# A change to a kernel

A Trainium2 kernel in raw Bass. Each change is traced through the code before it is run; then its result is given, and at the end why.

## The inputs

From the reference program:

~~~python
D_MODEL = 1024
BATCH = 1
SEQ = 256
DEPTH = 2
CHUNK = 64
Q_BLOCK = 128
HEAD_DIM = 64
N_HEADS_TOTAL = D_MODEL // HEAD_DIM
N_HEADS_B = N_HEADS_TOTAL // 4
N_HEADS_A = (N_HEADS_TOTAL - N_HEADS_B) // 2
N_HEADS_C = N_HEADS_TOTAL - N_HEADS_A - N_HEADS_B
DIFF_QK_DIM = HEAD_DIM // 2
DIFF_V_DIM = HEAD_DIM
WIDTH_A = N_HEADS_A * HEAD_DIM
WIDTH_B = N_HEADS_B * DIFF_V_DIM
WIDTH_C = N_HEADS_C * HEAD_DIM
B_QK_WIDTH = N_HEADS_B * 2 * DIFF_QK_DIM
D_MIX = WIDTH_A + WIDTH_B + WIDTH_C
IN_COLS = 3 * WIDTH_A + 2 * B_QK_WIDTH + WIDTH_B + 3 * WIDTH_C
LEFT_CHUNKS = 8
BAND = (LEFT_CHUNKS + 1) * CHUNK
REL_CLIP = 128
D_FF = 2816
NORM_EPS = 1e-6
NEG_INF = -1e30
FFN_RESIDUAL_WEIGHT = 0.5
MEM_LEN = 256
NSA_HEADS = 8
NSA_GROUPS = 2
NSA_HEAD_DIM = 64
CMP_BLOCK = 32
CMP_STRIDE = 16
CMP_HIDDEN = 4 * NSA_HEAD_DIM
SEL_BLOCK = 64
N_SEL = 16
WINDOW = 512
NSA_QBLOCK = 64
FORCE_SCORE = 1e4
GLA_HEADS = 4
GLA_HEAD_DK = 64
GLA_HEAD_DV = 128
GLA_RANK = 16
GLA_TAU = 16.0
def setup_inputs(seed=0):
    out = dict(first_inputs(seed))
    for name, value in second_inputs(seed + 1).items():
        if name != "x":
            out[name + "_2"] = value
    return out
def setup_inputs(seed=0):
    import zlib
    import numpy as np
    out = dict(_drawn_inputs(seed))
    spreads = {}
    factors = {'diff_lambda_q1': 3.687,
     'diff_lambda_k1': 8.0,
     'mem_2': 2.956,
     'ln_mix_2': 8.0,
     'b_merge_2': 8.0,
     'nsa_q_norm_2': 8.0,
     'nsa_k_norm_2': 8.0,
     'cmp_pe_2': 30.772,
     'gla_b_gate_2': 8.0,
     'gla_norm_2': 8.0,
     'mem_norm_2': 8.0,
     'mem_w_kv_2': 2.824,
     'mem_q_norm_2': 8.0,
     'mem_k_norm_2': 8.0,
     'ln_mlp_2': 5.934}
    for name, (base, spread) in spreads.items():
        noise = np.random.default_rng([zlib.crc32(name.encode()), seed]).standard_normal(out[name].shape)
        drawn = base * np.exp(spread * noise) if base else spread * noise
        out[name] = jnp.asarray(drawn.astype(out[name].dtype))
    for name, factor in factors.items():
        out[name] = (out[name] * factor).astype(out[name].dtype)
    return out
~~~

## The kernel

This version passes the check below. Parts that the changes do not touch are left out, as marked.

~~~python
import math
from collections import Counter
from contextlib import ExitStack
from dataclasses import dataclass
from typing import Any
import numpy as np
import concourse.bass as bass
from concourse import mybir
F32 = mybir.dt.float32
F32R = mybir.dt.float32r
I32 = mybir.dt.int32
ALU = mybir.AluOpType
ACT = mybir.ActivationFunctionType
AX = mybir.AxisListType
P = 128
S = 256
MT = S // P
D = 1024
KD = D // P
L = 2
EPS = 1e-6
BIG = 1e30
HUGE = 3e38
PIECE = 1024
RING = 4
AHEAD = 3
D_FF = 2816
FFN_STRIPS = D_FF // 256
# ... lines 29 to 34 left out
MLP_STRIPS = 4096 // 512
N_CMP = 15
PIECES2 = 2 * 4 + 13 * 4 + 8 + 12 + KD + MLP_STRIPS * 8
PIECES = L * (PIECES1 + PIECES2)
LEVELS = (128, 64, 32, 16, 8, 4, 2, 1)
SCORE, TURNED, OUT = (4, 5), 6, 7
SEG = ((0, P), (P, S))
BLOCKS = (0, P, 2 * P)
HEAD_COL = {"stick": QKV_C, "band": QKV_A}
# ... lines 44 to 48 left out
    def between(n=1):
        for _ in range(n):
            if work:
                order.append(work.pop(0))
    diff = [("qk", "diff")] + [("unit", "diff", t) for t in range(10)] + [("diff_norm", i) for i in range(3)]
    stick = [("qk", "stick")] + [("unit", "stick", t) for t in range(8)]
    band = [("qk", "band")] + [("unit", "band", t) for t in range(8)]
# ... lines 56 to 64 left out
    ready = lambda: sum(s in order for s in (("diff_norm", 2),)) + sum(
        ("unit", k, t) in order for k in ("stick", "band") for t in (3, 5, 7))
# ... lines 67 to 77 left out
    def between(n=1):
        for _ in range(n):
            if work:
                order.append(work.pop(0))
# ... lines 82 to 157 left out
def f32(a):
    return a.bitcast(F32)
def flat(a):
    return a.rearrange("p a b -> p (a b)")
# ... lines 162 to 190 left out
        hi=sb("hi", [P, RING, PIECE], F32R),
        lo=sb("lo", [P, RING, PIECE], F32R),
        x=sb("x", [P, MT, D]),
        h_hi=sb("h_hi", [P, KD, S], F32R),
        h_lo=sb("h_lo", [P, KD, S], F32R),
# ... lines 196 to 198 left out
        memkv=sb("memkv", [P, MT, 1024]),
# ... lines 200 to 206 left out
        psum=stack.enter_context(nc.psum_tensor("psum", [P, 8, 512], F32)),
# ... lines 208 to 216 left out
        self.ident = consts[:, 0:128]
# ... lines 218 to 229 left out
        self.work_post = tiles(big[:, 4096:6144])
        self.x_cells = (cell(2), cell(2), cell(2))
        self.scale = self.x_cells[2]
        self.f_cells = (cell(2), cell(2), cell(2), cell(2))
        self.eps = cell(1)
        self.inv_freq = cell(8)
        self.pre1 = special[:, 1024:1048].rearrange("p (i k) -> p i k", i=3)
        self.pre2 = special[:, 5536:5560].rearrange("p (i k) -> p i k", i=3)
# ... lines 238 to 244 left out
        self.post = [big[:, 6144 + 1024 * i:7168 + 1024 * i] for i in range(3)]
        self.band = big[:, 9216:10752].rearrange("p (h k) -> p h k", h=NA)
        self.alibi = special[:, 0:1024].rearrange("p (h k) -> p h k", h=NB)
        self.lam_in = special[:, 1056:1184].rearrange("p (i k) -> p i k", i=4)
        self.lam_c = special[:, 1184:1186]
        self.subln = special[:, 1216:1280]
        self.lam_t = special[:, 1280:1312]
# ... lines 252 to 254 left out
        self.lams = cell(8)
# ... lines 256 to 280 left out
        self.merged = self.merge[:, :, 2 * D:3 * D]
# ... lines 282 to 326 left out
        slot = c % RING
        if c >= RING:
            sp.wait_ge(sem["lo"], c - RING + 1)
        sp.dma_start(M.raw[:, slot, :], M.T["stream"][c]).then_inc(landed[slot], 16)
def pool_program(M, sem):
    pool = M.nc.gpsimd
    for c in range(PIECES):
        slot = c % RING
        pool.wait_ge(sem["hi"], c + 1)
        pool.tensor_tensor(M.lo[:, slot, :], M.raw[:, slot, :], f32(M.hi[:, slot, :]),
                           ALU.subtract).then_inc(sem["lo"], 1)
def pe_program(M, V, sem):
    pe, psum, hi, lo = M.nc.tensor, M.psum, M.hi, M.lo
    h_hi, h_lo, y_hi, y_lo, soft, qT, kT = M.h_hi, M.h_lo, M.y_hi, M.y_lo, M.soft, M.qT, M.kT
    n = Counter()
    free = {0: None, 1: None, "turned": None, "out": None}
    def nxt(name, k=1):
        n[name] += k
        return n[name]
    def wait_free(bank):
        if free[bank]:
            pe.wait_ge(sem[free[bank][0]], free[bank][1])
    def product(out, lhs_hi, lhs_lo, rhs_hi, rhs_lo, start, stop):
        pe.matmul(out, lhs_hi, rhs_hi, start=start, stop=False)
        pe.matmul(out, lhs_hi, rhs_lo, start=False, stop=False)
        return pe.matmul(out, lhs_lo, rhs_hi, start=False, stop=stop)
    def strip_piece(c, j, a_hi, a_lo, bank, feats=None):
# ... lines 354 to 360 stand in the diff
                w = slice(i * 512, i * 512 + 512)
                t = product(psum[:, bank + m, :], a_hi[:, k, m * P:m * P + P], a_lo[:, k, m * P:m * P + P],
                            hi[:, slot, w], lo[:, slot, w], k == 0, k == KD - 1)
        t.then_inc(sem["used"], 1)
    def rows_tile(c, m, kt, a_hi, a_lo, bank, start, stop):
        slot = c % RING
        for i in range(2):
            w = slice(i * 512, i * 512 + 512)
            t = product(psum[:, bank + 2 * m + i, :], a_hi[:, kt, m * P:m * P + P], a_lo[:, kt, m * P:m * P + P],
                        hi[:, slot, w], lo[:, slot, w], start, stop)
        return t
    def rows(c, kt, a_hi, a_lo, bank, start, stop=False):
        pe.wait_ge(sem["lo"], c + 1)
        for m in range(MT):
            t = rows_tile(c, m, kt, a_hi, a_lo, bank, start, stop)
        t.then_inc(sem["used"], 1)
    def last_rows(c, kt, n_kt, a_hi, a_lo, bank):
        for m in range(MT):
            for i in range(n_kt):
                if m == 0:
                    pe.wait_ge(sem["lo"], c + i + 1)
                t = rows_tile(c + i, m, kt + i, a_hi, a_lo, bank, False, i == n_kt - 1)
                if m:
# ... lines 384 to 413 stand in the diff
                for m in range(MT):
# ... lines 415 to 421 stand in the diff
            project(c, s)
            pe.wait_ge(sem["ylo"], s)
            for i in range(kts):
                rows(c + 4 + i, i, y_hi, y_lo, 4, s == n0 + 1 and i == 0)
            turn(s)
            c += 4 + kts
        pe.wait_ge(sem["ylo"], n0 + strips)
        last_rows(c, 0, kts, y_hi, y_lo, 4)
        return c + kts
    def turn_qk(kind):
        for col_n, (src, col, _, _) in enumerate(V.qk_jobs(kind, M)):
# ... lines 433 to 452 left out
    def causal_score(slot, q, k, ready):
        pe.wait_ge(sem["qk"], ready)
        wait_free(slot)
        bank = SCORE[slot]
# ... lines 457 to 463 stand in the diff
            keys = (m + 1) * P
# ... lines 465 to 510 left out
        for step in mix1_order():
            what = step[0]
            if what == "strip":
# ... lines 514 to 520 stand in the diff
                turn_qk(step[1])
                turned_qk[step[1]] = n["qk"]
            elif what == "unit":
                kind, t = step[1:]
                units = 8 if kind == "diff" else 6
                if t < units:
# ... lines 527 to 530 left out
                    else:
                        half = slice(64 * (t % 2), 64 * (t % 2) + 64)
# ... lines 533 to 556 left out
            elif what == "rows":
# ... lines 558 to 562 left out
                rows(c0 + 24 + i, kt, y_hi, y_lo, 0, i == 0)
            elif what == "last_rows":
# ... lines 565 to 571 stand in the diff
            strip_c[i] = at
            at += 8 if name == "cmp" else 4
        branch_c = {2: at, 1: at + 4, 0: at + 8}
# ... lines 575 to 737 left out
        for step in mix2_order():
            what = step[0]
            if what == "strip":
# ... lines 741 to 743 left out
                    evicted(i)
# ... lines 745 to 756 stand in the diff
                    evicted(9)
                    pe.wait_ge(sem["wlo"], 2 * layer + 2)
                cc = strip_c[9] + 4 * kv + j
                pe.wait_ge(sem["lo"], cc + 1)
# ... lines 761 to 766 left out
                t.then_inc(sem["used"], 1)
# ... lines 768 to 815 left out
            elif what == "rows":
# ... lines 817 to 820 left out
                if b == 1 and i == 0:
                    pe.wait_ge(sem["branch"], 4 * layer + 2)
                if b == 0 and i == 0:
                    pe.wait_ge(sem["branch"], 4 * layer + 4)
                pe.wait_ge(sem["y2lo"], 10 * layer + Y2_EVENT[4 * b + i])
                rows(branch_c[b] + i, 4 * b + i, y_hi, y_lo, 0, i == 0, i == 3)
# ... lines 827 to 853 stand in the diff
    y_hi, soft = M.y_hi, M.soft
    n = Counter()
    pturn = {0: None, 1: None}
    def nxt(name, k=1):
        n[name] += k
        return n[name]
    def own(instruction):
        instruction.then_inc(sem["act"], 1)
        act.wait_ge(sem["act"], nxt("act"))
    def load(target, source, name="par", **how):
        act.dma_start(target, source, **how).then_inc(sem[name], 16)
# ... lines 865 to 872 stand in the diff
            act.wait_ge(sem["used"], c - RING + 1)
        act.activation(M.hi[:, slot, :], M.raw[:, slot, :], ACT.Copy).then_inc(sem["hi"], 1)
    def rsqrt(cells):
# ... lines 876 to 878 left out
        act.activation(y, t, ACT.Exp, scale=-0.5).then_inc(sem["guess"], 1)
        return nxt("rstd")
    def row_scale(src, scratch, cells):
        for m in range(MT):
# ... lines 883 to 921 stand in the diff
        act_s = V.work_act[:, :, 0:width]
        def project(c, s):
            for j in range(4):
                round_piece(c + j + AHEAD)
            act.wait_ge(sem["used"], c + 4)
            if s == n0:
                act.wait_ge(sem["rstd"], rstd)
            if s:
                act.wait_ge(sem["prod"], s)
            for m in range(MT):
                t = act.activation(act_s[:, m, :], psum[:, m, 0:width], ACT.Silu if gated else ACT.Relu,
                                   scale=V.scale[:, m:m + 1])
            t.then_inc(sem["silu"], 1)
        def turn(c, s):
            act.wait_ge(sem["turned"], s + 1)
            act.wait_ge(sem["used"], c)
            act.activation(flat(y_hi[:, 0:kts, :]), flat(psum[:, 2:2 + kts // 2, :]), ACT.Copy).then_inc(sem["yhi"], 1)
        project(c, n0)
        c += 4
        turn(c, n0)
        for s in range(n0 + 1, n0 + strips):
            project(c, s)
            for i in range(kts):
                round_piece(c + 4 + i + AHEAD)
            c += 4 + kts
# ... lines 947 to 954 stand in the diff
            act.activation(target, psum[:, SCORE[i % 2], 0:S], ACT.Copy, scale=scale).then_inc(sem["qk"], 1)
    def exponentials(slot, segments):
        prob = soft[:, slot, 0, :]
        mn, total = V.stat[slot][0:2]
        for i, (col, width) in enumerate(segments):
            w = slice(col, col + width)
            act.wait_ge(sem["mn"], nxt("mn"))
            t = act.activation(prob[:, w], prob[:, w], ACT.Exp, scale=-1.0, bias=mn[:, i:i + 1],
                               accum_out=total[:, i:i + 1])
        t.then_inc(sem["exp"], 1)
    def high_part(out, src, done, name, scale=1.0):
        act.wait_ge(sem[done[0]], done[1])
        act.activation(out, src, ACT.Copy, scale=scale).then_inc(sem[name], 1)
    def take(dst, bank, y, done):
        for m in range(MT):
# ... lines 970 to 977 stand in the diff
# ... lines 978 to 983 left out
        for step in mix1_order():
# ... lines 985 to 990 stand in the diff
                act.wait_ge(sem["rstd"], rstd)
                take(V.z1[:, :, i * 512:i * 512 + 512], 2, V.scale, f"z{i}")
            elif what == "qk":
                turn_qk(step[1])
            elif what == "unit":
# ... lines 996 to 1014 left out
                if kind == "stick" and 0 <= t - 1 < units:
                    w = soft[:, (t - 1) % 2, 1, 0:384]
                    act.wait_ge(sem["logw"], nxt("logw"))
                    act.activation(w, w, ACT.Exp).then_inc(sem["w"], 1)
            elif what == "diff_norm" and step[1] == 0:
                rsqrt(V.ob_cells)
            elif what == "diff_norm" and step[1] == 2:
                high_part(flat(y_hi[:, 3:5, :]), psum[:, TURNED, :], ("obt", layer + 1), "y1hi")
# ... lines 1023 to 1030 stand in the diff
        for i, name in enumerate(names):
            strip_c[i] = at
            at += 8 if name == "cmp" else 4
        branch_c = {2: at, 1: at + 4, 0: at + 8}
        m_rstd = 0
        def squares(src, scratch, ss):
            for m in range(MT):
                for h in range(4):
                    t = act.activation(scratch[:, m, P * h:P * h + P], src[:, m, P * h:P * h + P], ACT.Square,
                                       accum_out=ss[:, 4 * m + h:4 * m + h + 1])
            t.then_inc(sem["ss"], 1)
# ... lines 1042 to 1070 left out
                t.then_inc(sem["ss"], 1)
# ... lines 1072 to 1076 left out
        for step in mix2_order():
# ... lines 1078 to 1088 left out
                    act.wait_ge(sem["used"], strip_c[i] + 4)
                    act.wait_ge(sem["rstd"], max(rstd, m_rstd))
                    take(V.dests[name], 2 * (i % 2), V.m_cells[2] if name == "mk" else V.scale, "z_" + name)
                elif name == "gr":
                    act.wait_ge(sem["used"], strip_c[i] + 4)
# ... lines 1094 to 1165 left out
            elif what == "branch":
# ... lines 1167 to 1180 stand in the diff
        load(M.special[:, 0:1024], T["special1"])
        load(V.lam_in, T["lams"][layer].partition_broadcast(P))
# ... lines 1183 to 1206 left out
    for c in range(AHEAD):
        round_piece(c)
    act.wait_ge(sem["angles"], 1)
# ... lines 1210 to 1246 stand in the diff
    dve, psum, x = M.nc.vector, M.psum, M.x
# ... lines 1248 to 1251 left out
    def nxt(name, k=1):
        n[name] += k
        return n[name]
# ... lines 1255 to 1257 left out
    def own(instruction):
        instruction.then_inc(sem["dve"], 1)
        dve.wait_ge(sem["dve"], nxt("dve"))
# ... lines 1261 to 1266 left out
        dve.tensor_tensor(y, y, t, ALU.mult).then_inc(sem["rstd"], 1)
        return nxt("rstd")
    def root(cells, width):
        ss = cells[0]
# ... lines 1271 to 1305 stand in the diff
        act_s, prod_s = V.work_act[:, :, 0:width], V.work_prod[:, :, 0:width]
        for s in range(n0, n0 + strips):
            dve.wait_ge(sem["silu"], s + 1)
            if s:
                dve.wait_ge(sem["turned"], s)
            if s == n0:
                dve.wait_ge(sem["rstd"], rstd)
            if gated:
                for m in range(MT):
                    t = dve.scalar_tensor_tensor(prod_s[:, m, :], psum[:, m, width:2 * width], V.scale[:, m:m + 1],
                                                 act_s[:, m, :], ALU.mult, ALU.mult)
            else:
                t = dve.tensor_tensor(prod_s, act_s, act_s, ALU.mult)
            t.then_inc(sem["prod"], 1)
            dve.wait_ge(sem["yhi"], s + 1)
            dve.tensor_tensor(flat(y_lo[:, 0:kts, :]), flat(psum[:, 2:2 + kts // 2, :]), f32(flat(y_hi[:, 0:kts, :])),
                              ALU.subtract).then_inc(sem["ylo"], 1)
            if once and s == n0:
                once()
# ... lines 1325 to 1336 stand in the diff
    def minima(slot, tables, segments):
# ... lines 1338 to 1359 left out
    def take(dst, bank, y, done):
        for m in range(MT):
# ... lines 1362 to 1376 stand in the diff
        def score(kind, u):
# ... lines 1378 to 1443 left out
                dve.wait_ge(sem["rstd"], n["ob"])
# ... lines 1445 to 1449 left out
        for step in mix1_order():
            what = step[0]
            if what == "take" and step[1] % 2 == 0:
                i = step[1]
# ... lines 1454 to 1459 stand in the diff
                if t < units:
# ... lines 1461 to 1467 left out
                if kind == "stick" and 0 <= t - 1 < units:
                    late(t - 1)
# ... lines 1470 to 1478 stand in the diff
        dve.tensor_tensor(tmps[1], x2, sin, ALU.mult)
# ... lines 1480 to 1483 left out
    def mix2(layer, c0, rstd):
        names = STRIPS2
        strip_c, at = {}, c0
# ... lines 1487 to 1489 left out
        branch_c = {2: at, 1: at + 4, 0: at + 8}
        m_rstd = 0
        merges = 0
        done = {}
# ... lines 1494 to 1527 left out
                dve.wait_ge(sem["rstd"], done["prep"])
# ... lines 1529 to 1547 left out
                dve.wait_ge(sem["ss"], nxt("ss"))
                done["mq"] = root(V.cells8, P)
            elif i == 1:
                dve.wait_ge(sem["ss"], nxt("ss"))
# ... lines 1552 to 1554 left out
                dve.wait_ge(sem["rstd"], done["mk"])
# ... lines 1556 to 1566 left out
                dve.wait_ge(sem["rstd"], done["mq"])
# ... lines 1568 to 1598 left out
                dve.wait_ge(sem["ss"], nxt("ss"))
                done["gla"] = root(V.cells8, P)
            elif i == 3:
                dve.wait_ge(sem["rstd"], done["gla"])
# ... lines 1603 to 1679 left out
                dve.wait_ge(sem["rstd"], r)
# ... lines 1681 to 1729 left out
        def nsa_unit(t):
# ... lines 1731 to 1748 left out
            elif t < NSA_UNITS:
# ... lines 1750 to 1763 stand in the diff
                features(V.pre2[:, 2, :], y_hi, y_lo, (4, 5, 6, 7))
                dve.wait_ge(sem["ss"], nxt("ss"))
                m_rstd = root(V.m_cells, D)
            elif what == "take":
                i = step[1]
                name = names[i]
                if name in ("nk", "mv", "z3", "gv"):
                    dve.wait_ge(sem["used"], strip_c[i] + 4)
                    dve.wait_ge(sem["rstd"], max(rstd, m_rstd))
                    take(V.dests[name], 2 * (i % 2), V.m_cells[2] if name == "mv" else V.scale, "z_" + name)
                elif name == "merge":
                    cols = slice(512 * merges, 512 * merges + 512)
                    merges += 1
                    dve.wait_ge(sem["used"], strip_c[i] + 4)
# ... lines 1778 to 1787 left out
                dve.wait_ge(sem["used"], strip_c[9] + 8)
# ... lines 1789 to 1809 left out
                nsa_unit(step[1])
# ... lines 1811 to 1828 stand in the diff
    own(dve.tensor_copy(V.pos_f, V.pos_i))
# ... lines 1830 to 1838 left out
    rest = 2 * math.pi - 6.28125
# ... lines 1840 to 1843 left out
    for _ in range(2):
        own(dve.tensor_scalar(turns, angf, math.pi, -2 * math.pi, ALU.is_gt, ALU.mult))
        own(dve.tensor_tensor(angf, angf, turns, ALU.add))
        own(dve.tensor_scalar(turns, angf, -math.pi, 2 * math.pi, ALU.is_lt, ALU.mult))
# ... lines 1848 to 1873 stand in the diff
        M = memory(nc, T, stack)
        V = Views(M)
        sem = {name: stack.enter_context(nc.semaphore("s_" + name)) for name in SEMAPHORES}
        landed = [stack.enter_context(nc.semaphore(f"s_landed{i}")) for i in range(RING)]
# ... lines 1878 to 1895 left out
    both = np.concatenate([gate.reshape(D, FFN_STRIPS, 256), up.reshape(D, FFN_STRIPS, 256)], 2).reshape(D, -1)
# ... lines 1897 to 1913 left out
        before = np.concatenate([ks, kw, kc, vc, q, mq, gr, vs, vw, g, gl, pad, gq, gk, gv], 1)
# ... lines 1915 to 1946 left out
    for i, half in enumerate(LEVELS[1:]):
# ... lines 1948 to 1962 left out
    band = a["rel_bias"][:, :, rel]
# ... lines 1964 to 1967 left out
        "pre1": for_next(np.stack([by_tile(a[n]) for n in ("ffn1_pre_g", "mix_pre_g", "ffn2_pre_g")], 2)),
# ... lines 1969 to 1972 left out
        "pre2": for_next(np.stack([by_tile(a[n]) for n in ("ln_mix_2", "ln_mlp_2", "mem_norm_2")], 2)),
# ... lines 1974 to 1992 left out
~~~

## The check

Each version is built for the chip and then run in the instruction-level simulator with its race detector on. The run must end, and the outputs must be finite and agree with the reference within bounds. A version can fail by a data race, a semaphore race, a deadlock, NaN or inf, wrong values, a read of memory that it has not written, or a refusal by the build. The simulator fills memory that was never written with NaN and refuses most reads of bytes that still belong to an earlier tile.

## Change 1, to the kernel above

~~~diff
--- before.py
+++ after.py
@@ -354,7 +354,7 @@
         pe.wait_ge(sem["lo"], c + 1)
         slot = c % RING
         if feats is not None:
-            pe.wait_ge(sem["xlo"], 4 * feats + j + 1)
+            pe.wait_ge(sem["xlo"], 8 * feats + 4 + j + 1)
         for i in range(2):
             k = 2 * j + i
             for m in range(MT):
@@ -384,30 +384,52 @@
                     t.then_inc(sem["used"], 1)
             if m == 0:
                 t.then_inc(sem["f"], 1)
-    def features(src, banks, ready, until):
+    def turned_tile(src, m, pairs, banks, ready, until):
+        f = n["feats"]
+        for pair in pairs:
+            if ready and pair % 2 == 0:
+                pe.wait_ge(sem[ready], until + 2 * m + pair // 2 + 1)
+            if m:
+                pe.wait_ge(sem["xlo"], 8 * f + pair + 1)
+            for i in range(2):
+                k = 2 * pair + i
+                t = pe.transpose(psum[:, banks[pair], i * P:i * P + P], src[:, m, k * P:k * P + P], V.ident)
+            t.then_inc(sem["xt"], 1)
+    def features(src, banks):
         for m in range(MT):
-            if ready:
-                pe.wait_ge(sem[ready], until + m)
-            for pair, bank in enumerate(banks):
-                for i in range(2):
-                    k = 2 * pair + i
-                    t = pe.transpose(psum[:, bank, i * S + m * P:i * S + m * P + P], src[:, m, k * P:k * P + P],
-                                     V.ident)
+            turned_tile(src, m, range(4), banks, None, 0)
+        n["feats"] += 1
+    def enter(src, banks, ready, until, c, tile_piece, pair_of):
+        f = n["feats"]
+        turned_tile(src, 0, range(4), banks, ready, until)
+        for m in range(MT):
+            for j in range(4):
+                pe.wait_ge(sem["lo"], c + j + 1)
+                pe.wait_ge(sem["xlo"], 8 * f + 4 * m + pair_of(j) + 1)
+                t = tile_piece(c + j, m, j)
                 if m:
-                    t.then_inc(sem["xt"], 1)
+                    t.then_inc(sem["used"], 1)
+                elif j in (1, 2):
+                    turned_tile(src, 1, range(2 * j - 2, 2 * j), banks, ready, until)
         n["feats"] += 1
-        return n["feats"] - 1
-    def x_features(banks):
+    def strip_tile(c, m, j):
+        slot = c % RING
+        for i in range(2):
+            k, w = 2 * j + i, slice(i * 512, i * 512 + 512)
+            t = product(psum[:, m, :], h_hi[:, k, m * P:m * P + P], h_lo[:, k, m * P:m * P + P],
+                        hi[:, slot, w], lo[:, slot, w], k == 0, k == KD - 1)
+        return t
+    def enter_stage(c, banks):
         stage = n["stage"]
         n["stage"] += 1
-        return features(M.x, banks, "x" if stage else None, 2 * stage - 1)
-    def feed_forward(c, strips, gated, n0, feats):
+        enter(M.x, banks, "x" if stage else None, 4 * (stage - 1), c, strip_tile, lambda j: j)
+    def feed_forward(c, strips, gated, n0):
         kts = 2 if gated else 4
-        def project(c, s, feats=None):
+        def project(c, s):
             if s:
                 pe.wait_ge(sem["prod"], s)
             for j in range(4):
-                strip_piece(c + j, j, h_hi, h_lo, 0, feats)
+                strip_piece(c + j, j, h_hi, h_lo, 0)
         def turn(s):
             pe.wait_ge(sem["prod"], s + 1)
             for i in range(kts):
@@ -415,7 +437,6 @@
                     t = pe.transpose(psum[:, 2 + i // 2, (i % 2) * S + m * P:(i % 2) * S + m * P + P],
                                      V.work_prod[:, m, i * P:i * P + P], V.ident)
             t.then_inc(sem["turned"], 1)
-        project(c, n0, feats)
         turn(n0)
         c += 4
         for s in range(n0 + 1, n0 + strips):
@@ -457,7 +478,7 @@
         pe.matmul(psum[:, bank, 0:P], q[:, 0:P], k[:, 0:P], start=True, stop=True)
         pe.matmul(psum[:, bank, P:P + S], q[:, P:S], k, start=True, stop=True).then_inc(sem["score"], 1)
         free[slot] = ("mn", nxt("mn", 2))
-    def mix1(layer, c0, feats):
+    def mix1(layer, c0):
         turned_qk = {}
         def diff_score(u):
             h, m, slot = u // 2, u % 2, u % 2
@@ -514,7 +535,8 @@
                 i, j = step[1:]
                 if i > 1 and j == 0:
                     pe.wait_ge(sem[f"z{i - 2}"], layer + 1)
-                strip_piece(c0 + 4 * i + j, j, h_hi, h_lo, 2 * (i % 2), None if i else feats)
+                if i:
+                    strip_piece(c0 + 4 * i + j, j, h_hi, h_lo, 2 * (i % 2))
             elif what == "qk":
                 for i in {"diff": (0,), "stick": (1, 2, 3), "band": (3, 4, 5)}[step[1]]:
                     pe.wait_ge(sem[f"z{i}"], layer + 1)
@@ -565,7 +587,7 @@
                 pe.wait_ge(sem["y1lo"], 7 * layer + Y1_EVENT[OUT_ORDER[-1]])
                 last_rows(c0 + 24 + KD - 2, OUT_ORDER[-2], 2, y_hi, y_lo, 0)
         return c0 + 24 + KD
-    def mix2(layer, c0, feats):
+    def mix2(layer, c0):
         names = STRIPS2
         strip_c, at = {}, c0
         for i, name in enumerate(names):
@@ -745,12 +767,11 @@
                 a_hi, a_lo = (y_hi, y_lo) if name in ("mk", "mv") else (h_hi, h_lo)
                 if name == "mk" and j == 0:
                     pe.wait_ge(sem["par"], 16 * (8 * L + 9 * (layer + 1)))
-                given = {"nk": feats, "mk": n["feats"] - 1}.get(name)
-                strip_piece(strip_c[i] + j, j, a_hi, a_lo, 2 * (i % 2), given)
+                if i:
+                    strip_piece(strip_c[i] + j, j, a_hi, a_lo, 2 * (i % 2), n["feats"] - 1 if name == "mk" else None)
             elif what == "memory_in":
                 pe.wait_ge(sem["mem_in"], 16 * layer + 16)
-                pe.wait_ge(sem["xlo"], 4 * feats + 4)
-                features(M.memkv, (4, 5, 6, 7), None, 0)
+                features(M.memkv, (4, 5, 6, 7))
             elif what == "cmp":
                 kv, j = step[1:]
                 if kv == 0 and j == 0:
@@ -827,27 +848,29 @@
             elif what == "last_branch":
                 pe.wait_ge(sem["y2lo"], 10 * layer + Y2_EVENT[3])
                 last_rows(branch_c[0] + 2, 2, 2, y_hi, y_lo, 0)
-                feats = features(V.merged, (4, 5, 6, 7), "merged", 2 * layer + 1)
                 c = branch_c[0] + 4
-                for i in range(KD - 2):
-                    if i % 2 == 0:
-                        pe.wait_ge(sem["xlo"], 4 * feats + i // 2 + 1)
-                    if i == 0:
-                        pe.wait_ge(sem["merged"], 2 * layer + 2)
-                    rows(c + i, i, h_hi, h_lo, 0, i == 0)
-                pe.wait_ge(sem["xlo"], 4 * feats + 4)
+                enter(V.merged, (4, 5, 6, 7), "merged", 4 * layer, c,
+                      lambda cc, m, j: rows_tile(cc, m, j, h_hi, h_lo, 0, j == 0, False), lambda j: j // 2)
+                pe.wait_ge(sem["xlo"], 8 * n["feats"])
+                for i in range(4, KD - 2):
+                    rows(c + i, i, h_hi, h_lo, 0, False)
                 last_rows(c + KD - 2, KD - 2, 2, h_hi, h_lo, 0)
                 c += KD
         return c
     pe.wait_ge(sem["const"], 32)
     c = 0
     for layer in range(L):
-        c = feed_forward(c, FFN_STRIPS, True, 2 * layer * FFN_STRIPS, x_features((2, 3, 4, 5)))
-        c = mix1(layer, c, x_features((2, 3, 4, 5)))
-        c = feed_forward(c, FFN_STRIPS, True, (2 * layer + 1) * FFN_STRIPS, x_features((4, 5, 6, 7)))
+        enter_stage(c, (2, 3, 4, 5))
+        c = feed_forward(c, FFN_STRIPS, True, 2 * layer * FFN_STRIPS)
+        enter_stage(c, (2, 3, 4, 5))
+        c = mix1(layer, c)
+        enter_stage(c, (4, 5, 6, 7))
+        c = feed_forward(c, FFN_STRIPS, True, (2 * layer + 1) * FFN_STRIPS)
     for layer in range(L):
-        c = mix2(layer, c, x_features((2, 3, 4, 5)))
-        c = feed_forward(c, MLP_STRIPS, False, 4 * FFN_STRIPS + layer * MLP_STRIPS, x_features((4, 5, 6, 7)))
+        enter_stage(c, (2, 3, 4, 5))
+        c = mix2(layer, c)
+        enter_stage(c, (4, 5, 6, 7))
+        c = feed_forward(c, MLP_STRIPS, False, 4 * FFN_STRIPS + layer * MLP_STRIPS)
     assert c == PIECES
 def act_program(M, V, sem, landed):
     act, psum, T = M.nc.scalar, M.psum, M.T
@@ -865,8 +888,9 @@
     def exp_and_ln():
         act.preload_act_table_set("natural_log_exp_and_others")
     def round_piece(c):
-        if c >= PIECES:
+        if c >= PIECES or c < n["rounded"]:
             return
+        n["rounded"] = c + 1
         slot = c % RING
         act.wait_ge(landed[slot], 16 * (c // RING + 1))
         if c >= RING:
@@ -883,39 +907,51 @@
             t = act.activation(scratch[:, m, :], src[:, m, :], ACT.Square, accum_out=cells[0][:, m:m + 1])
         t.then_inc(sem["ss"], 1)
         return rsqrt(cells)
-    def features(gain, out_hi, banks):
+    def features(gain, out_hi, banks, between=None):
         f = n["feats"]
         n["feats"] += 1
-        for pair, bank in enumerate(banks):
-            act.wait_ge(sem["xt"], 4 * f + pair + 1)
-            for i in range(2):
-                k = 2 * pair + i
-                t = act.activation(out_hi[:, k, :], psum[:, bank, i * S:i * S + S], ACT.Copy,
-                                   scale=1.0 if gain is None else gain[:, k:k + 1])
-            t.then_inc(sem["xhi"], 1)
+        for m in range(MT):
+            toks = slice(m * P, m * P + P)
+            for pair, bank in enumerate(banks):
+                act.wait_ge(sem["xt"], 8 * f + 4 * m + pair + 1)
+                for i in range(2):
+                    k = 2 * pair + i
+                    t = act.activation(out_hi[:, k, toks], psum[:, bank, i * P:i * P + P], ACT.Copy,
+                                       scale=1.0 if gain is None else gain[:, k:k + 1])
+                t.then_inc(sem["xhi"], 1)
+            if m == 0 and between:
+                between()
         return f
-    def x_features(gain, banks):
-        f = features(gain, M.h_hi, banks)
-        act.wait_ge(sem["x"], 2 * n["stage"])
+    def x_features(gain, banks, between=None):
+        f = features(gain, M.h_hi, banks, between)
+        act.wait_ge(sem["x"], 4 * n["stage"])
         n["stage"] += 1
         return f, row_scale(M.x, V.work_sq, V.x_cells)
-    def add_norm(bank, m, done):
-        ss, _, t, y = (a[:, m:m + 1] for a in V.f_cells)
+    def row_squares(bank, m, done):
         act.wait_ge(sem[done[0]], done[1])
         act.activation(V.work_sq[:, m, :], flat(psum[:, bank + 2 * m:bank + 2 * m + 2, :]), ACT.Square,
-                       accum_out=ss).then_inc(sem["fss"], 1)
-        act.wait_ge(sem["fss"], nxt("fss"))
+                       accum_out=V.f_cells[0][:, m:m + 1]).then_inc(sem["fss"], 1)
+        nxt("fss")
+    def row_guess(m):
+        ss, _, t, y = (a[:, m:m + 1] for a in V.f_cells)
+        act.wait_ge(sem["fss"], n["fss"])
         own(act.activation(t, ss, ACT.Ln, scale=1.0 / D, bias=V.eps))
         act.activation(y, t, ACT.Exp, scale=-0.5).then_inc(sem["fguess"], 1)
     def last_rows(c, n_kt, bank, norm):
         round_piece(c + AHEAD)
         f = nxt("f")
         if norm:
-            add_norm(bank, 0, ("f", f))
+            row_squares(bank, 0, ("f", f))
+            row_guess(0)
         for i in range(1, n_kt):
             round_piece(c + i + AHEAD)
         if norm:
-            add_norm(bank, 1, ("used", c + n_kt))
+            row_squares(bank, 1, ("used", c + n_kt))
+        def between():
+            if norm:
+                row_guess(1)
+            round_piece(c + n_kt + AHEAD)
+        return between
     def feed_forward(c, strips, gated, n0, rstd):
         kts = 2 if gated else 4
         width = kts * P
@@ -947,8 +983,7 @@
             turn(c, s)
         if gated:
             exp_and_ln()
-        last_rows(c, kts, 4, gated)
-        return c + kts
+        return c + kts, last_rows(c, kts, 4, gated)
     def turn_qk(kind):
         for i, (_, _, target, scale) in enumerate(V.qk_jobs(kind, M)):
             act.wait_ge(sem["qkt"], nxt("qkt"))
@@ -970,8 +1005,6 @@
             t = act.activation(dst[:, m, :], psum[:, bank + m, 0:dst.shape[2]], ACT.Copy, scale=y[:, m:m + 1])
         t.then_inc(sem[done], 1)
     def mix1(layer, c0, rstd):
-        act.wait_ge(sem["lamp"], layer + 1)
-        act.activation(V.lams[:, 2:4], V.lams[:, 0:2], ACT.Exp).then_inc(sem["lame"], 1)
         def stick_logs(u):
             slot = u % 2
             a = soft[:, slot, 0, 0:384]
@@ -985,6 +1018,9 @@
             what = step[0]
             if what == "strip":
                 round_piece(c0 + 4 * step[1] + step[2] + AHEAD)
+            elif what == "take" and step[1] == 0:
+                act.wait_ge(sem["lamp"], layer + 1)
+                act.activation(V.lams[:, 2:4], V.lams[:, 0:2], ACT.Exp).then_inc(sem["lame"], 1)
             elif what == "take" and step[1] % 2:
                 i = step[1]
                 act.wait_ge(sem["used"], c0 + 4 * i + 4)
@@ -1023,8 +1059,8 @@
             elif what == "rows":
                 round_piece(c0 + 24 + step[1] + AHEAD)
             elif what == "last_rows":
-                last_rows(c0 + 24 + KD - 2, 2, 0, True)
-        return c0 + 24 + KD
+                rest = last_rows(c0 + 24 + KD - 2, 2, 0, True)
+        return c0 + 24 + KD, rest
     def mix2(layer, c0, rstd):
         names = STRIPS2
         strip_c, at = {}, c0
@@ -1167,14 +1203,14 @@
                 if step[1:] == (2, 0):
                     exp_and_ln()
             elif what == "last_branch":
-                last_rows(branch_c[0] + 2, 2, 0, False)
+                rest = last_rows(branch_c[0] + 2, 2, 0, False)
                 c = branch_c[0] + 4
-                features(None, M.h_hi, (4, 5, 6, 7))
+                features(None, M.h_hi, (4, 5, 6, 7), rest)
                 for i in range(KD - 2):
                     round_piece(c + i + AHEAD)
-                last_rows(c + KD - 2, 2, 0, False)
+                rest = last_rows(c + KD - 2, 2, 0, False)
                 c += KD
-        return c
+        return c, rest
     def layer1_loads(layer):
         for i in range(3):
             load(V.post[i], T["post1"][layer, i].partition_broadcast(P))
@@ -1210,37 +1246,37 @@
     act.activation(V.trig_flat, V.hid[0][:, 0:48], ACT.Sin).then_inc(sem["act"], 1)
     n["act"] += 1
     act.wait_ge(sem["const"], 32)
-    c = 0
+    c, rest = 0, None
     for layer in range(L):
         exp_and_ln()
         act.wait_ge(sem["pre1"], 16 * layer + 16)
-        _, rstd = x_features(V.pre1[:, 0, :], (2, 3, 4, 5))
+        _, rstd = x_features(V.pre1[:, 0, :], (2, 3, 4, 5), rest)
         layer1_loads(layer)
-        c = feed_forward(c, FFN_STRIPS, True, 2 * layer * FFN_STRIPS, rstd)
-        _, rstd = x_features(V.pre1[:, 1, :], (2, 3, 4, 5))
-        c = mix1(layer, c, rstd)
-        f, rstd = x_features(V.pre1[:, 2, :], (4, 5, 6, 7))
-        act.wait_ge(sem["xlo"], 4 * f + 4)
+        c, rest = feed_forward(c, FFN_STRIPS, True, 2 * layer * FFN_STRIPS, rstd)
+        _, rstd = x_features(V.pre1[:, 1, :], (2, 3, 4, 5), rest)
+        c, rest = mix1(layer, c, rstd)
+        f, rstd = x_features(V.pre1[:, 2, :], (4, 5, 6, 7), rest)
+        act.wait_ge(sem["xlo"], 8 * f + 8)
         if layer + 1 < L:
             load(V.pre1, T["pre1"][layer + 1], "pre1")
-        c = feed_forward(c, FFN_STRIPS, True, (2 * layer + 1) * FFN_STRIPS, rstd)
+        c, rest = feed_forward(c, FFN_STRIPS, True, (2 * layer + 1) * FFN_STRIPS, rstd)
     for layer in range(L):
         exp_and_ln()
         act.wait_ge(sem["pre2"], 16 * layer + 16)
-        f, rstd = x_features(V.pre2[:, 0, :], (2, 3, 4, 5))
+        f, rstd = x_features(V.pre2[:, 0, :], (2, 3, 4, 5), rest)
         if layer == 0:
             load(V.masks_flat, T["masks"], "masks")
             load_mem()
         layer2_loads(layer)
-        c = mix2(layer, c, rstd)
-        f, rstd = x_features(V.pre2[:, 1, :], (4, 5, 6, 7))
-        act.wait_ge(sem["xlo"], 4 * f + 4)
+        c, rest = mix2(layer, c, rstd)
+        f, rstd = x_features(V.pre2[:, 1, :], (4, 5, 6, 7), rest)
+        act.wait_ge(sem["xlo"], 8 * f + 8)
         if layer + 1 < L:
             load(V.pre2, T["pre2"][layer + 1], "pre2")
             load_mem()
-        c = feed_forward(c, MLP_STRIPS, False, 4 * FFN_STRIPS + layer * MLP_STRIPS, rstd)
+        c, rest = feed_forward(c, MLP_STRIPS, False, 4 * FFN_STRIPS + layer * MLP_STRIPS, rstd)
     assert c == PIECES
-    act.wait_ge(sem["x"], 2 * (L * 5))
+    act.wait_ge(sem["x"], 4 * (L * 5))
     act.dma_start(T["out"].rearrange("b (m p) d -> p (b m) d", p=P), M.x[:, :, :]).then_inc(sem["stored"], 16)
     act.wait_ge(sem["stored"], 16)
 def dve_program(M, V, sem):
@@ -1271,35 +1307,54 @@
         dve.tensor_scalar(ss, ss, 1.0 / width, EPS, ALU.mult, ALU.add).then_inc(sem["var"], 1)
         nxt("var")
         return rsqrt(cells)
-    def features(gain, out_hi, out_lo, banks):
-        for pair, bank in enumerate(banks):
-            dve.wait_ge(sem["xhi"], nxt("xhi"))
-            for i in range(2):
-                k = 2 * pair + i
-                t = dve.scalar_tensor_tensor(out_lo[:, k, :], psum[:, bank, i * S:i * S + S],
-                                             1.0 if gain is None else gain[:, k:k + 1], f32(out_hi[:, k, :]),
-                                             ALU.mult, ALU.subtract)
-            t.then_inc(sem["xlo"], 1)
-    def x_features(gain, banks):
-        features(gain, M.h_hi, M.h_lo, banks)
+    def features(gain, out_hi, out_lo, banks, between=None):
+        for m in range(MT):
+            toks = slice(m * P, m * P + P)
+            for pair, bank in enumerate(banks):
+                dve.wait_ge(sem["xhi"], nxt("xhi"))
+                if gain is None:
+                    both = slice(2 * pair, 2 * pair + 2)
+                    t = dve.tensor_tensor(out_lo[:, both, toks],
+                                          psum[:, bank, 0:S].rearrange("p (i t) -> p i t", i=2),
+                                          f32(out_hi[:, both, toks]), ALU.subtract)
+                else:
+                    for i in range(2):
+                        k = 2 * pair + i
+                        t = dve.scalar_tensor_tensor(out_lo[:, k, toks], psum[:, bank, i * P:i * P + P],
+                                                     gain[:, k:k + 1], f32(out_hi[:, k, toks]), ALU.mult,
+                                                     ALU.subtract)
+                t.then_inc(sem["xlo"], 1)
+            if m == 0 and between:
+                between()
+    def x_features(gain, banks, between=None):
+        features(gain, M.h_hi, M.h_lo, banks, between)
         dve.wait_ge(sem["ss"], nxt("ss"))
         return root(V.x_cells, D)
-    def add_norm(gain, bank, m):
+    def row_gain(gain, bank, m):
+        ss, v = (a[:, m:m + 1] for a in V.f_cells[0:2])
         f = flat(psum[:, bank + 2 * m:bank + 2 * m + 2, :])
-        ss, v, t, y = (a[:, m:m + 1] for a in V.f_cells)
         dve.wait_ge(sem["fss"], nxt("fss"))
         dve.tensor_scalar(v, ss, 1.0 / D, EPS, ALU.mult, ALU.add)
-        dve.tensor_tensor(V.work_post[:, m, :], f, gain, ALU.mult).then_inc(sem["dve"], 1)
-        dve.wait_ge(sem["dve"], nxt("dve"))
+        own(dve.tensor_tensor(f, f, gain, ALU.mult))
+    def row_add(bank, m):
+        v, t, y = (a[:, m:m + 1] for a in V.f_cells[1:4])
         dve.wait_ge(sem["fguess"], nxt("fguess"))
-        own(dve.scalar_tensor_tensor(t, v, y, y, ALU.mult, ALU.mult))
-        own(dve.scalar_tensor_tensor(y, t, 3.0, y, ALU.subtract, ALU.mult))
-        dve.scalar_tensor_tensor(x[:, m, :], V.work_post[:, m, :], y, x[:, m, :], ALU.mult,
-                                 ALU.add).then_inc(sem["x"], 1)
+        own(dve.tensor_scalar(t, y, v, y, ALU.mult, ALU.mult))
+        own(dve.tensor_scalar(y, t, 3.0, y, ALU.subtract, ALU.mult))
+        for half in range(2):
+            w = slice(512 * half, 512 * half + 512)
+            dve.scalar_tensor_tensor(x[:, m, w], psum[:, bank + 2 * m + half, :], y, x[:, m, w], ALU.mult,
+                                     ALU.add).then_inc(sem["x"], 1)
+    def add_norm(gain, bank):
+        row_gain(gain, bank, 0)
+        row_add(bank, 0)
+        row_gain(gain, bank, 1)
+        return lambda: row_add(bank, 1)
     def add_plain(bank, m, done):
         dve.wait_ge(sem[done[0]], done[1])
-        dve.tensor_tensor(x[:, m, :], x[:, m, :], flat(psum[:, bank + 2 * m:bank + 2 * m + 2, :]),
-                          ALU.add).then_inc(sem["x"], 1)
+        for half in range(2):
+            w = slice(512 * half, 512 * half + 512)
+            dve.tensor_tensor(x[:, m, w], x[:, m, w], psum[:, bank + 2 * m + half, :], ALU.add).then_inc(sem["x"], 1)
     def feed_forward(c, strips, gated, n0, rstd, gain, once=None):
         kts = 2 if gated else 4
         width = kts * P
@@ -1325,12 +1380,9 @@
         c += 4 * strips + kts * strips
         f = nxt("f")
         if gated:
-            add_norm(gain, 4, 0)
-            add_norm(gain, 4, 1)
-        else:
-            add_plain(4, 0, ("f", f))
-            add_plain(4, 1, ("used", c))
-        return c
+            return c, add_norm(gain, 4)
+        add_plain(4, 0, ("f", f))
+        return c, lambda: add_plain(4, 1, ("used", c))
     def low_part(out, src, high, name_hi, name_lo):
         dve.wait_ge(sem[name_hi], nxt(name_hi))
         dve.tensor_tensor(out, src, f32(high), ALU.subtract).then_inc(sem[name_lo], 1)
@@ -1362,15 +1414,6 @@
             t = dve.tensor_scalar(dst[:, m, :], psum[:, bank + m, 0:dst.shape[2]], y[:, m:m + 1], None, ALU.mult)
         t.then_inc(sem[done], 1)
     def mix1(layer, c0, rstd):
-        own(dve.tensor_scalar(V.band, V.band, -1.0, None, ALU.mult))
-        dve.memset(V.band[0:64, :, 192:256], BIG)
-        for i in range(2):
-            own(dve.tensor_tensor_reduce(V.lam_t, V.lam_in[:, 2 * i, :], V.lam_in[:, 2 * i + 1, :], 1.0, 0.0,
-                                         ALU.mult, ALU.add, V.lams[:, i:i + 1]))
-        dve.tensor_scalar(V.subln, V.subln, V.lam_c[:, 1:2], None, ALU.mult).then_inc(sem["lamp"], 1)
-        dve.wait_ge(sem["lame"], layer + 1)
-        own(dve.tensor_tensor(V.lams[:, 4:5], V.lams[:, 3:4], V.lams[:, 2:3], ALU.subtract))
-        own(dve.tensor_tensor(V.lams[:, 5:6], V.lams[:, 4:5], V.lam_c[:, 0:1], ALU.subtract))
         minus_lam = V.lams[:, 5:6]
         o3 = V.ob.rearrange("p (g d) -> p g d", d=64)
         q3 = V.ob2.rearrange("p (g d) -> p g d", d=64)
@@ -1454,6 +1497,10 @@
                 dve.wait_ge(sem["used"], c0 + 4 * i + 4)
                 dve.wait_ge(sem["rstd"], rstd)
                 take(V.z1[:, :, i * 512:i * 512 + 512], 0, V.scale, f"z{i}")
+                if i == 0:
+                    dve.wait_ge(sem["lame"], layer + 1)
+                    own(dve.tensor_tensor(V.lams[:, 4:5], V.lams[:, 3:4], V.lams[:, 2:3], ALU.subtract))
+                    own(dve.tensor_tensor(V.lams[:, 5:6], V.lams[:, 4:5], V.lam_c[:, 0:1], ALU.subtract))
             elif what == "unit":
                 kind, t = step[1:]
                 units = 8 if kind == "diff" else 6
@@ -1470,9 +1517,7 @@
             elif what == "diff_norm":
                 diff_norm(step[1])
         nxt("f")
-        add_norm(V.post[1], 0, 0)
-        add_norm(V.post[1], 0, 1)
-        return c0 + 24 + KD
+        return c0 + 24 + KD, add_norm(V.post[1], 0)
     def rotate(q4, cos, sin, tmps):
         x1, x2 = q4[..., 0:8], q4[..., 8:16]
         dve.tensor_tensor(tmps[0], x1, cos, ALU.mult)
@@ -1750,14 +1795,20 @@
                 j, b, g = (t - 1) // 4, (t - 1) // 2 % 2, (t - 1) % 2
                 at = (1 + b) * 8 + 2 * j + g
                 normalise(t % 2, SEG, [V.gates[:, m, at:at + 1] for m in range(MT)])
-        def branch(b, m, gated, name):
+        def branch(b, m):
             g = V.merge[:, m, b * D:b * D + D]
             dve.wait_ge(sem["sigmoid"], 6 * layer + 2 * (2 - b) + m + 1)
             t = dve.tensor_tensor(g, g, flat(psum[:, 2 * m:2 * m + 2, :]), ALU.mult)
-            if b != 2:
-                own(t)
-                t = dve.tensor_tensor(V.merged[:, m, :], V.merged[:, m, :], g, ALU.add)
-            t.then_inc(sem[name], 1)
+            if b == 2:
+                t.then_inc(sem["branch"], 1)
+                return
+            own(t)
+            if b == 1:
+                dve.tensor_tensor(V.merged[:, m, :], V.merged[:, m, :], g, ALU.add).then_inc(sem["branch"], 1)
+                return
+            for half in range(2):
+                w = slice(512 * half, 512 * half + 512)
+                dve.tensor_tensor(V.merged[:, m, w], V.merged[:, m, w], g[:, w], ALU.add).then_inc(sem["merged"], 1)
         for step in mix2_order():
             what = step[0]
             if what == "memory_in":
@@ -1811,18 +1862,17 @@
             elif what == "branch":
                 b, m = step[1:]
                 dve.wait_ge(sem["used"], branch_c[b] + 4)
-                branch(b, m, None, "branch")
+                branch(b, m)
             elif what == "last_branch":
                 c = branch_c[0] + 4
                 dve.wait_ge(sem["f"], nxt("f"))
-                branch(0, 0, None, "merged")
-                dve.wait_ge(sem["used"], c)
-                branch(0, 1, None, "merged")
-                features(None, M.h_hi, M.h_lo, (4, 5, 6, 7))
-                c += KD
+                branch(0, 0)
+                def second_tile():
+                    dve.wait_ge(sem["used"], c)
+                    branch(0, 1)
+                features(None, M.h_hi, M.h_lo, (4, 5, 6, 7), second_tile)
                 add_plain(0, 0, ("f", nxt("f")))
-                add_plain(0, 1, ("used", c))
-        return c
+        return c + KD, lambda: add_plain(0, 1, ("used", c + KD))
     dve.memset(M.small[:, 500:503], 0.0).then_inc(sem["dve"], 1)
     n["dve"] += 1
     dve.wait_ge(sem["rot"], 80)
@@ -1848,26 +1898,34 @@
         own(dve.tensor_tensor(angf, angf, turns, ALU.add))
     dve.memset(V.eps, EPS)
     dve.tensor_scalar(angf, angf, 3.1415925, -3.1415925, ALU.min, ALU.max).then_inc(sem["angles"], 1)
-    def scale_gains(layer):
+    def scale_tables(layer):
         dve.wait_ge(sem["par"], 16 * 8 * (layer + 1))
         for i, weight in enumerate((0.5, 1.0, 0.5)):
             t = dve.tensor_scalar(V.post[i], V.post[i], weight / -2, None, ALU.mult)
         own(t)
-    c = 0
+        own(dve.tensor_scalar(V.band, V.band, -1.0, None, ALU.mult))
+        dve.memset(V.band[0:64, :, 192:256], BIG)
+        for i in range(2):
+            own(dve.tensor_tensor_reduce(V.lam_t, V.lam_in[:, 2 * i, :], V.lam_in[:, 2 * i + 1, :], 1.0, 0.0,
+                                         ALU.mult, ALU.add, V.lams[:, i:i + 1]))
+        dve.tensor_scalar(V.subln, V.subln, V.lam_c[:, 1:2], None, ALU.mult).then_inc(sem["lamp"], 1)
+    c, rest = 0, None
     for layer in range(L):
         dve.wait_ge(sem["pre1"], 16 * layer + 16)
-        rstd = x_features(V.pre1[:, 0, :], (2, 3, 4, 5))
-        c = feed_forward(c, FFN_STRIPS, True, 2 * layer * FFN_STRIPS, rstd, V.post[0], lambda: scale_gains(layer))
-        rstd = x_features(V.pre1[:, 1, :], (2, 3, 4, 5))
-        c = mix1(layer, c, rstd)
-        rstd = x_features(V.pre1[:, 2, :], (4, 5, 6, 7))
-        c = feed_forward(c, FFN_STRIPS, True, (2 * layer + 1) * FFN_STRIPS, rstd, V.post[2])
+        rstd = x_features(V.pre1[:, 0, :], (2, 3, 4, 5), rest)
+        c, rest = feed_forward(c, FFN_STRIPS, True, 2 * layer * FFN_STRIPS, rstd, V.post[0],
+                               lambda: scale_tables(layer))
+        rstd = x_features(V.pre1[:, 1, :], (2, 3, 4, 5), rest)
+        c, rest = mix1(layer, c, rstd)
+        rstd = x_features(V.pre1[:, 2, :], (4, 5, 6, 7), rest)
+        c, rest = feed_forward(c, FFN_STRIPS, True, (2 * layer + 1) * FFN_STRIPS, rstd, V.post[2])
     for layer in range(L):
         dve.wait_ge(sem["pre2"], 16 * layer + 16)
-        rstd = x_features(V.pre2[:, 0, :], (2, 3, 4, 5))
-        c = mix2(layer, c, rstd)
-        rstd = x_features(V.pre2[:, 1, :], (4, 5, 6, 7))
-        c = feed_forward(c, MLP_STRIPS, False, 4 * FFN_STRIPS + layer * MLP_STRIPS, rstd, None)
+        rstd = x_features(V.pre2[:, 0, :], (2, 3, 4, 5), rest)
+        c, rest = mix2(layer, c, rstd)
+        rstd = x_features(V.pre2[:, 1, :], (4, 5, 6, 7), rest)
+        c, rest = feed_forward(c, MLP_STRIPS, False, 4 * FFN_STRIPS + layer * MLP_STRIPS, rstd, None)
+    rest()
     assert c == PIECES
 def build(nc, T):
     with ExitStack() as stack:
~~~

### Trace

1. Inventory, in diff order.
- PE `strip_piece`: `xlo` wait becomes `8*feats+4+j+1`.
- PE `turned_tile`, `features`, `enter`, `strip_tile`, `enter_stage`: transposes go per token tile into columns `i*P` of each bank. The first four pieces run tile 0, then tile 1. Semaphores `x`, `merged`, `xt`, `xlo`, `lo`, `used`.
- PE `feed_forward`, `mix1`, `mix2`: first strip moves to `enter`; `memory_in` loses an `xlo` wait; `last_branch` uses `enter`.
- ACT: `round_piece` skips repeats; features per tile with `between`; `add_norm` splits into `row_squares` and `row_guess`; lambda exp moves to take 0.
- DVE: features per tile, gain product in place in PSUM, `x` and `merged` incremented per half row, tile 1's add deferred through `rest`, lambda and band tables moved into `scale_tables`.

2. Counts of `xt`, `xhi`, `xlo`. Each feature set gives 2 tiles × 4 pairs = 8. ACT waits `8*f + 4*m + pair + 1`; PE before tile 1 waits `xlo` at `8*f + pair + 1`. With f=0, pair 2: tile 1 waits 3, meaning DVE has read tile 0's bank, and DVE itself followed ACT's `xhi`. Bank reuse is ordered. `strip_piece` for "mk" uses `n["feats"] - 1`, the memory set, and waits for 8f+5 up to 8f+8, tile 1's pair j. That is right, since tile 0 comes first in the count.

3. Counts of `x`. `row_add` and `add_plain` each give two increments per tile, four per stage. PE at stage 1 has `until`=0: tile 0 waits 1 (pair 0) and 2 (pair 2), tile 1 waits 3 and 4. Half 0 is columns 0–511, k 0–3, pairs 0 and 1. Pair 3 rides on pair 2's wait. At stage 9 `until`=32, last value 36. The final store waits 4·10=40, and there are ten stages, so it is reached only after the trailing `rest()`.

4. Does a transpose land in a bank still holding output? Gated feed-forward into `mix1`: output tile 0 is in 4, 5 and tile 1 in 6, 7; features use 2–5. Pair 2 writes bank 4 after `x`+2, when both halves have been read. Bank 2 held turned products, read by DVE before the `ylo` wait; the gated `turn` does not write bank 3. Tile 1's sum in 6, 7 is not touched before `x`+4. `mix1` into feed-forward: output in 0–3, features in 4–7, `strip_tile` writes `psum[:, m, :]`, banks 0 and 1, both tile 0's output, read by `x`+2. Bank 2 is next written by `turn`, after tile 1's `x` wait, and bank 3 only by a later stage's transposes. No overlap.

5. Do the interleaved accumulations lose their bits? The open group is in bank 0 or 1 while transposes write other banks. The Trainium skill's PSUM page ties a first-matmul clear to its own bank and quadrants, so the group survives. In `last_branch`, tile 0 goes to 0, 1 and tile 1 to 2, 3, transposes to 4–7.

6. Is bank 0 free in `last_branch` when `rows_tile` starts? DVE's `branch` multiplies by both banks of the tile, `own`s it, and only then increments `merged` twice. PE waits `4*layer + 2*m + pair//2 + 1`. Tile 1's first product follows `merged`+3. `pair_of = j//2` matches kt=j. Pieces 4 and 5 run after `8 * n["feats"]`, the whole set.

7. Can the stage entry deadlock? Four pieces stay in the ring until tile 1. ACT's `last_rows` rounds up to c+2 for next start c; `between` rounds c+3, waiting `used` >= c, met by the previous stage. ACT reaches `between` after tile 0's four `xt`, all issued before any product. DVE: `row_add(0)` needs `row_guess(0)`, present; `row_gain(1)` needs `row_squares(1)`, issued before ACT's features; tile 1's add needs `row_guess(1)`, in `between`, which needs only `fss`. PE blocks at j=1 on `x`+3, which needs none of its later work.

8. The first stage has `rest` None, so piece 3 is not rounded in `between`. PE needs `lo` 4 only at j=3; tile 1's transposes are issued after j=1 and j=2. ACT therefore finishes its features, enters `feed_forward` and rounds piece 3. Piece 4 then waits `used` 1, given by tile 1's j=0. This ends well.

9. Duplicate rounding: `project` asks for c+3 again; `n["rounded"]` = c+4 skips it, so `hi` still counts pieces once. In `mix2` `last_branch`, rounding reaches c+2, `between` gives c+3, the loop skips i=0 and continues with c+4. Sequence intact.

10. Removed wait in `memory_in`: `xlo` `4*feats+4`. `enter` for strip 0 ends with `8*f + 8`, so banks 4, 5 are free. The new memory tile 1 wait requires ACT and DVE to reach their own memory step; ACT's earlier roundings need only earlier pieces. Part of the ACT code there is left out.

11. The in-place product `tensor_tensor(f, f, gain)`: one PSUM input, fp32 output, VectorE may write it. ACT's square finished first because DVE waits `fss`. `row_add` reads after `own`. `tensor_scalar(t, y, v, y, mult, mult)` gives v·y², then (t−3)·y, matching the −1/2 folded into `post`. The pointer scalars are fp32 like the data. `v` is followed by an `own`ed instruction on the same engine and further waits before its read.

12. Per-half `x` writes: PE may read half 0 while DVE writes half 1; the bytes are disjoint. ACT's row scale waits the full four. `h_hi` tile 1 is written while PE reads tile 0: columns 128–255 against 0–127. The None-gain form pairs [P,2,128] with `psum[:, bank, 0:S]` split i=2; shapes agree.

13. Moved tables: `scale_tables` runs after `par` ≥ 128·(layer+1), the wait that also preceded the old reads of band and lambdas. `lamp` then feeds ACT's exp at take 0, and DVE waits `lame` after its take 0. ACT's earlier steps are roundings only. `lams[0:2]` is rewritten in layer 1 after layer 0's `lame`. The exp table set is loaded by `exp_and_ln()` before `last_rows`. New post loads follow the `x` wait, hence after `row_gain(1)` read them.

14. Closures: `second_tile` and the returned lambda see c = `branch_c[0] + 4`, no longer altered; waits are `used` c and c+8. `f` counts stay two per `mix2`.

15. Weighing: no fault found. The riskiest new access is `strip_tile` writing banks 0 and 1 after `mix1`, while tile 1's output is still pending in 2 and 3; `pe.wait_ge(sem[ready], until + 2 * m + pair // 2 + 1)` closes it. The remaining risk is in unseen mix2 lines. The forecast is a pass.

Verdict before the run: it passes the check (chance of passing: 83 in 100).

### Result

The version passed the check. It also gave the right result on a Trainium2 chip.

## Why change 1 passed

A near version failed with a data race:

~~~text
PsumBankConflict: PSUM bank conflict (core 0): Activation READ(psum) and the earlier DVE READ(psum) both use PSUM bank 4, partitions 0-31, and nothing orders them: the earlier instruction is DVE instruction #88 and engine Activation is only synchronized with DVE instructions through #87.
Prior Instruction I-17389 : DVE TensorTensor wait:S[s_f]>=1 out=[dt.float32@psum_set:[[4096, 128], [1, 1024]]] in=[dt.float32@psum_set+2048:[[4096, 128], [1, 1024]], dt.float32@big_set+6144:[[12904, 128], [1, 1024]]] op=AluOpType.mult  update:S[s_dve]++1
[cut]
~~~

From that version to this one (the hunks that bear on the fault; 2 others are left out):

~~~diff
--- before.py
+++ after.py
@@ -1330,14 +1331,11 @@
         dve.wait_ge(sem["ss"], nxt("ss"))
         return root(V.x_cells, D)
-    def row_gain(gain, bank, m, scaled, done):
+    def row_gain(gain, bank, m):
         ss, v = (a[:, m:m + 1] for a in V.f_cells[0:2])
-        dve.wait_ge(sem[done[0]], done[1])
-        if m:
-            dve.wait_ge(sem["fss"], n["fss"] + 1)
-        own(dve.tensor_tensor(flat(psum[:, scaled:scaled + 2, :]), flat(psum[:, bank + 2 * m:bank + 2 * m + 2, :]),
-                              gain, ALU.mult))
+        f = flat(psum[:, bank + 2 * m:bank + 2 * m + 2, :])
         dve.wait_ge(sem["fss"], nxt("fss"))
-        own(dve.tensor_scalar(v, ss, 1.0 / D, EPS, ALU.mult, ALU.add))
-    def row_add(m, scaled):
+        dve.tensor_scalar(v, ss, 1.0 / D, EPS, ALU.mult, ALU.add)
+        own(dve.tensor_tensor(f, f, gain, ALU.mult))
+    def row_add(bank, m):
         v, t, y = (a[:, m:m + 1] for a in V.f_cells[1:4])
         dve.wait_ge(sem["fguess"], nxt("fguess"))
@@ -1346,11 +1344,11 @@
         for half in range(2):
             w = slice(512 * half, 512 * half + 512)
-            dve.scalar_tensor_tensor(x[:, m, w], psum[:, scaled + half, :], y, x[:, m, w], ALU.mult,
+            dve.scalar_tensor_tensor(x[:, m, w], psum[:, bank + 2 * m + half, :], y, x[:, m, w], ALU.mult,
                                      ALU.add).then_inc(sem["x"], 1)
-    def add_norm(gain, bank, scaled, f, last):
-        row_gain(gain, bank, 0, scaled, ("f", f))
-        row_add(0, scaled)
-        row_gain(gain, bank, 1, bank + 2, ("used", last))
-        return lambda: row_add(1, bank + 2)
+    def add_norm(gain, bank):
+        row_gain(gain, bank, 0)
+        row_add(bank, 0)
+        row_gain(gain, bank, 1)
+        return lambda: row_add(bank, 1)
     def add_plain(bank, m, done):
         dve.wait_ge(sem[done[0]], done[1])
@@ -1383,5 +1381,5 @@
         f = nxt("f")
         if gated:
-            return c, add_norm(gain, 4, 0, f, c)
+            return c, add_norm(gain, 4)
         add_plain(4, 0, ("f", f))
         return c, lambda: add_plain(4, 1, ("used", c))
~~~

Tile 0's output in PSUM has two readers: ACT's `row_squares` (Square) and DVE's gain product in `row_gain`. In the passing version DVE runs `dve.wait_ge(sem["fss"], nxt("fss"))` before `own(dve.tensor_tensor(f, f, gain, ALU.mult))`. Square raises `fss` on completion, so the two are ordered.

The near version waited only on `done`, which is `("f", f)` for tile 0, and took the `fss` wait first only `if m:`. Its message shows exactly that: DVE TensorTensor `wait:S[s_f]>=1`, input at `psum_set+2048`, which at 512 fp32 per bank is bank 4, output at bank 0 (`add_norm(gain, 4, 0, f, c)`). The other party is an Activation read of bank 4, likely the Square of tile 0, which also waits only on `f`. Both are reads, so nothing is overwritten; the conflict is the bank itself.

The rule comes from the Trainium skill's PSUM page, and the message agrees: two engines on one bank and quadrant at once collide, a ScalarE read with a VectorE read included, and the chip raises an error and mostly returns wrong data to the readers. Harm from the near version on a chip is thus expected (not run). With `fss` first, multiplying in place is also safe.

The trace in hindsight. The forecast was right. Step 11 decided it: "ACT's square finished first because DVE waits `fss`". It used that for the in-place overwrite; the same wait also orders the two reads of one bank, which the step did not say. Step 15 ranked `strip_tile` as the riskiest access, while the near version broke at the gain product. Step 10 rested partly on left-out ACT lines, and step 13 partly on left-out uses of the band and lambda tables. The pass settles, for the simulator, the doubts left open there, and the chip run gave the right result.

To carry over. When a normalisation is split so that ScalarE squares a PSUM output and VectorE multiplies the same banks, check that a completion semaphore orders the two even where both only read. A shared wait on the producer, here `f`, orders neither against the other.
